# A change to a kernel

A Trainium2 kernel in raw Bass. Each change is traced through the code before it is run; then its result is given, and at the end why.

## The inputs

From the reference program:

~~~python
D_MODEL = 1024
BATCH = 1
SEQ = 256
DEPTH = 2
D_MIX = D_MODEL
GROUP_W = D_MIX // 4
HEAD_DIM = 64
GLA_HEADS = GROUP_W // HEAD_DIM
GLA_GATE_RANK = 16
GLA_GATE_NORMALIZER = 16.0
GLA_CHUNK = 64
FOX_HEADS = GROUP_W // HEAD_DIM
FOX_BLOCK = 128
SSM_HEADS = GROUP_W // HEAD_DIM
SSM_HEAD_DIM = HEAD_DIM
SSM_GROUPS = 2
SSM_STATE = 128
SSM_CONV = 4
SSM_CHUNK = 128
SSM_XBC = GROUP_W + 2 * SSM_GROUPS * SSM_STATE
SC_GROUPS = 4
SC_CONV = 3
D_FF = 2816
EPS = 1e-6
GLA_COLS = 4 * GROUP_W + GLA_GATE_RANK
FOX_COLS = 3 * GROUP_W + FOX_HEADS
SSM_COLS = GROUP_W + SSM_XBC + SSM_HEADS
SC_COLS = 3 * GROUP_W
IN_COLS = GLA_COLS + FOX_COLS + SSM_COLS + SC_COLS
NSA_HEADS = 8
NSA_KV_HEADS = 2
NSA_GROUP = NSA_HEADS // NSA_KV_HEADS
MOBA_HEADS = 8
MIX_WIDTH = (NSA_HEADS + MOBA_HEADS) * HEAD_DIM
ROT_DIM = HEAD_DIM // 4
ROPE_THETA = 500000.0
CMP_LEN = 32
CMP_STRIDE = 16
CMP_HIDDEN = 256
SLC_BLOCK = 64
SLC_TOPN = 16
WINDOW = 512
MOBA_BLOCK = 256
MOBA_TOPK = 3
def setup_inputs(seed=0):
    out = dict(first_inputs(seed))
    for name, value in second_inputs(seed + 1).items():
        if name != "x":
            out[name + "_2"] = value
    return out
def setup_inputs(seed=0):
    import zlib
    import numpy as np
    out = dict(_drawn_inputs(seed))
    spreads = {}
    factors = {'ffn1_norm': 3.231,
     'gla_b_gate': 3.86,
     'gla_norm': 8.0,
     'fox_b_forget': 2.673,
     'fox_q_norm': 6.02,
     'fox_k_norm': 7.46,
     'fox_out_norm': 4.628,
     'ssm_conv_b': 3.214,
     'ssm_norm': 4.972,
     'sc_out_norm': 5.037,
     'ffn2_norm': 5.89,
     'norm_ffn1_2': 8.0,
     'norm_mix_2': 8.0,
     'pos_ck_2': 8.0,
     'pos_cv_2': 18.985,
     'norm_ffn2_2': 8.0,
     'norm_final_2': 7.847}
    for name, (base, spread) in spreads.items():
        noise = np.random.default_rng([zlib.crc32(name.encode()), seed]).standard_normal(out[name].shape)
        drawn = base * np.exp(spread * noise) if base else spread * noise
        out[name] = jnp.asarray(drawn.astype(out[name].dtype))
    for name, factor in factors.items():
        out[name] = (out[name] * factor).astype(out[name].dtype)
    return out
~~~

## The kernel

This version passes the check below. Parts that the changes do not touch are left out, as marked.

~~~python
from contextlib import ExitStack
import numpy as np
import concourse.bass as bass
from concourse import mybir
F32 = mybir.dt.float32
F32R = mybir.dt.float32r
I32 = mybir.dt.int32
ALU = mybir.AluOpType
ACT = mybir.ActivationFunctionType
AX = mybir.AxisListType.X
P = 128
SEQ, D, FF, DEPTH = 256, 1024, 2816, 2
NT = SEQ // P
KD = D // P
GW, HD, H = 256, 64, 4
EPS = 1e-6
# ... lines 17 to 22 left out
FFN_SLOTS = 3 * STEPS
# ... lines 24 to 31 left out
N_SLOTS = DEPTH * (LAYER1 + LAYER2)
NCMP = 15
NCT = 16
MIX_W = 16640
SPARE = 8192
# ... lines 37 to 65 left out
def positions(mix):
    skips = [FFN_SLOTS + c for c in SKIPS[mix]]
    pos = [n + sum(n >= skip for skip in skips) for n in range(2 * FFN_SLOTS + mix)]
    assert pos[FFN_SLOTS + mix] % RING == 0 and (pos[-1] + 1) % RING == 0
    return pos
def columns(fields):
    at, out = 0, {}
# ... lines 73 to 84 left out
    def add(self, name, bank, by_slot=None, times=1):
# ... lines 86 to 91 left out
def ffn_turns(t, f, mixer):
# ... lines 93 to 95 left out
    end = FFN_SLOTS - 1 + f * (FFN_SLOTS + mixer)
    for T in range(NT):
        for half in range(2):
            t.add(("acc", f, T, half), 4 + 2 * T + half, by_slot=end if (T, half) == (NT - 1, 1) else None)
def out_turns(t, mixer):
    end = FFN_SLOTS + mixer - 1
    for T in range(NT):
        for half in range(2):
            t.add(("wo", T, half), 4 + 2 * T + half, by_slot=end if (T, half) == (NT - 1, 1) else None)
def first_turns():
# ... lines 106 to 109 left out
    t.add(("R", "mix"), 7)
# ... lines 111 to 127 left out
def second_turns():
# ... lines 129 to 132 left out
    t.add(("R", "mix"), 7)
# ... lines 134 to 147 left out
        for at, name, bank in ((GATES_TURNED, "gatesT", 7), (HID0_TURNED, ("hidT", 0), 7), (KC_DONE, "kc", 4), (CMP_SCORED, "cmp_s", 4),
                               (CMP_TURNED, "cmp_pt", 2), (HID1_TURNED, ("hidT", 1), 0), (VC_DONE, "vc", 1),
                               (CMP_WEIGHED, ("cmp_o", 0), 2), (CMP_WEIGHED, ("cmp_o", 1), 3)):
# ... lines 151 to 157 left out
class Layer:
    def __init__(self, l, blk):
# ... lines 160 to 164 left out
        self.deep = l + blk * DEPTH
        self.each = self.deep + 1
        self.slot0 = l * (LAYER2 if blk else LAYER1) + blk * DEPTH * LAYER1
    def bank(self, name):
        b, k, _, _ = self.turns.of[name]
        return b, self.l * self.turns.count[b] + (self.blk * DEPTH * TURNS1.count[b] + k)
    def fulls(self, name):
        b, _, k, _ = self.turns.of[name]
        return self.l * self.turns.fulls[b] + (self.blk * DEPTH * TURNS1.fulls[b] + k)
    def raw_use(self, n):
        place = self.pos[n] % RING
        per = [sum(p % RING == place for p in positions(m)) for m in (MIX1, MIX2)]
        return place, self.l * per[self.blk] + (self.blk * DEPTH * per[0] + sum(p % RING == place for p in self.pos[:n]))
# ... lines 178 to 184 left out
def build(nc, x_d, w_d, gain_d, last_gain_d, par1_d, par2_d, con_d, out_d):
    with ExitStack() as ctx:
# ... lines 187 to 193 left out
        x = sb("x", [P, NT, D])
        xs = sb("xs", [P, NT, D])
# ... lines 196 to 209 left out
        stat = sb("stat", [P, 256])
        mix = sb("mix", [P, MIX_W])
        kept = mix[:, 0:4 * SEQ].rearrange("p (s c n) -> p s c n", s=2, c=2)
# ... lines 213 to 247 left out
        def m1(name, width):
            return mix[:, M1_[name]:M1_[name] + width]
        def m2(name, width):
            return mix[:, M2_[name]:M2_[name] + width]
        s_x = [sem(f"x_loaded{half}") for half in range(2)]
        s_rest = sem("rest_of_con_loaded")
        s_con, s_par, s_gain, s_out = sem("con_loaded"), sem("par_loaded"), sem("gain_loaded"), sem("out_stored")
# ... lines 255 to 260 left out
        sq_done = sem("sq_done")
# ... lines 262 to 267 left out
        act_own, dve_own = sem("act_own"), sem("dve_own")
        sm_max = sem("sm_max")
        events = {}
        def ev(name):
            if name not in events:
                events[name] = sem(name)
            return events[name]
# ... lines 275 to 280 left out
        def wait_drained(eng, L, name):
            b, k = L.bank(name)
            eng.wait_ge(bank_read[b], k + 2)
# ... lines 284 to 287 left out
        def updated(eng, L, w, T, half):
            if w == 0:
                b, k = L.bank(("R", 0) if (T, half) == (NT - 1, 1) else ("acc", 0, T, half))
                eng.wait_ge(bank_read[b], k + 1)
            else:
                wait_drained(eng, L, ("acc", 0, T, half) if w == 1 else ("wo", T, half))
# ... lines 294 to 313 left out
            def step(self, ins):
                self.n += 1
                ins.then_inc(self.done, 1)
            def wait(self):
                self.eng.wait_ge(self.done, self.n)
            def link(self, ins):
                self.step(ins)
                self.wait()
# ... lines 322 to 325 left out
                c = (m == Q1) * 512
                return m2("qr", 1024)[:, c:c + 512]
            c = [M0, M1, M2, M3].index(m) * 512
            return m2("mr", 2048)[:, c:c + 512]
        y_sum = xs[:].rearrange("p t n -> p (t n)")[:, 0:1024]
        y_moba = xs[:].rearrange("p t n -> p (t n)")[:, 1024:2048]
        last_gain = mix[:, SPARE:SPARE + D]
        layers = [Layer(l, blk) for blk in range(2) for l in range(DEPTH)]
        behind = dict(zip(range(len(layers)), layers[1:]))
        block = ctx.enter_context(nc.Block())
        @block.sync
        def _(sp):
            def snap(value):
                return value if isinstance(value, int) else sp.snap(value)
            def load(L, n, i=0):
                place, uses = L.raw_use(n)
                slot = snap(L.slot0 + n + RING * i)
                free = snap(L.splits(L.before(n)) + RING * i)
                sp.wait_ge(split_done, free)
                sp.dma_start(raw[:, place, :], w_d[bass.ds(slot, 1)].rearrange("a p n -> (a p) n")).then_inc(s_raw[place], 16)
            def layer(l, blk):
                L = Layer(l, blk)
                mixer = MIX2 if blk else MIX1
                begun = L.deep == 0
                if begun:
                    for n in range(RING):
                        load(L, n)
                        if n < 2:
                            half = slice(n * 512, n * 512 + 512)
                            sp.dma_start(x[:, :, half], x_d[:, :, half]).then_inc(s_x[n], 16)
                with sp.Fori(0, FFN_SLOTS // RING - begun) as i:
                    for n in range(RING):
                        load(L, n, i + begun)
                row = snap(l + 0)
                done = snap(L.slot0 + RING)
                sp.wait_ge(slot_used, done)
                src, width = (par2_d, PAR2_W) if blk else (par1_d, PAR1_W)
                sp.dma_start(par[:, 0:width], src[bass.ds(row, 1)].rearrange("a p n -> (a p) n")).then_inc(s_par, 16)
                for n in range(FFN_SLOTS, FFN_SLOTS + mixer):
                    load(L, n)
                with sp.Fori(0, FFN_SLOTS // RING) as i:
                    for n in range(RING):
                        load(L, FFN_SLOTS + mixer + n, i)
                if L.deep == 2 * DEPTH - 1:
                    mixed = snap(L.slot0 + FFN_SLOTS + mixer + RING)
                    sp.wait_ge(slot_used, mixed)
                    sp.dma_start(last_gain, last_gain_d).then_inc(s_par, 16)
                row = snap(L.deep + 1)
                b, k = L.bank(("norm", 2, KD // 2 - 1))
                used = snap(k + 2)
                sp.wait_ge(bank_read[b], used)
                sp.dma_start(gain[:], gain_d[bass.ds(row, 1)].rearrange("a p n -> (a p) n")).then_inc(s_gain, 16)
            def last_uses(place):
                return (sum(p % RING == place for p in positions(MIX1)) + sum(p % RING == place for p in positions(MIX2))) * DEPTH
# ... lines 380 to 389 stand in the diff
            for place in range(RING):
                sp.wait_ge(s_raw[place], 16 * last_uses(place))
        @block.gpsimd
        def _(pool):
            def split_lo(L, n, i=0):
                place, _ = L.raw_use(n)
                pool.wait_ge(hi_done, L.slot0 + (n + 1) + RING * i)
                nc.gpsimd.tensor_tensor(wlo[:, place, :], raw[:, place, :], whi[:, place, :].bitcast(F32), ALU.subtract).then_inc(split_done, 1)
            pool.sem_inc(split_done, RING)
            for L in layers:
                mixer = MIX2 if L.blk else MIX1
                with pool.Fori(0, FFN_SLOTS // RING) as i:
                    for n in range(RING):
                        split_lo(L, n, i)
                for n in range(FFN_SLOTS, FFN_SLOTS + mixer):
                    split_lo(L, n)
                with pool.Fori(0, FFN_SLOTS // RING) as i:
                    for n in range(RING):
                        split_lo(L, FFN_SLOTS + mixer + n, i)
        @block.tensor
        def _(pe):
            def wait_slot(L, n, i=0):
                pe.wait_ge(split_done, L.splits(n) + RING * i)
            def fm_part(L, n, out, ks, w, start, stop, ready=None, wide=False):
                r = L.pos[n] % RING
                for k in ks:
                    both = turned_x(w, k)
                    if ready is not None and k % 2 == 0:
                        ready(k // 2)
                    hi, lo = whi[:, r, k * P:(k + 1) * P], wlo[:, r, k * P:(k + 1) * P]
                    if wide:
                        pe.matmul(out, hi, both.rearrange("p c n -> p (c n)"), start=start and k == 0, stop=False, skip_group_check=True)
                    else:
                        pe.matmul(out[:, 0:SEQ], hi, both[:, 0, :], start=start and k == 0, stop=False, skip_group_check=True)
                        pe.matmul(out[:, 0:SEQ], hi, both[:, 1, :], start=False, stop=False, skip_group_check=True)
                    mm = pe.matmul(out[:, 0:SEQ], lo, both[:, 0, :], start=False, stop=stop and k == KD - 1, skip_group_check=True)
                return mm
            def fm_tile(L, n, out, i=0, w=0, ready=None, midway=None, wide=False):
                wait_slot(L, n, i)
                fm_part(L, n, out, range(KD // 2), w, True, False, ready, wide)
                if midway is not None:
                    midway()
                fm_part(L, n, out, range(KD // 2, KD), w, False, True, ready, wide).then_inc(slot_used, 1)
            def head(L, w, n, first, second, wide=False):
                ready = lambda j: early_ready(pe, L, w, j)
                low, high = range(KD // 2), range(KD // 2, KD)
                wait_slot(L, n)
                fm_part(L, n, first, low, w, True, False, ready, wide)
                x_turned(L, w, 1)
                wait_slot(L, n + 1)
                fm_part(L, n + 1, second, low, w, wide, False, None, wide)
                fm_part(L, n, first, high, w, False, True, ready, wide).then_inc(slot_used, 1)
                fm_part(L, n + 1, second, high, w, False, True, None, wide).then_inc(slot_used, 1)
            def root_spread(L, w, name):
                out = claim(pe, L, name)
                pe.wait_ge(ev("root_ready"), 3 * L.deep + w + 1)
                for T in range(NT):
                    mm = pe.matmul(out[:, T * P:(T + 1) * P], stat[:, T:T + 1].to_broadcast([P, P]), ident, start=(T == 0), stop=True,
# ... lines 448 to 466 left out
            def acc_part(L, n, ahi, alo, acc, half, T, first, last):
                r = L.pos[n] % RING
                o = (claim(pe, L, acc(T, half)) if first else psum(L, acc(T, half)))[:]
# ... lines 470 to 473 left out
                if last and (T, half) != (NT - 1, 1):
                    full(L, acc(T, half), mm)
                return mm
            def acc_slot(L, n, ahi, alo, acc, first=False, i=0):
                wait_slot(L, n, i)
                for half in range(2):
                    for T in range(NT):
                        mm = acc_part(L, n, ahi, alo, acc, half, T, first, False)
                mm.then_inc(slot_used, 1)
            def tail(L, slots, acc, next_norm):
                last = slots[-1][0]
                for half in range(2):
                    for n, ahi, alo, inputs_ready in slots:
# ... lines 487 to 489 left out
                        for T in range(NT):
                            mm = acc_part(L, n, ahi, alo, acc, half, T, False, n == last)
# ... lines 492 to 495 left out
            def last_tail(L, slots, acc):
                last = slots[-1][0]
                for n, ahi, alo, inputs_ready in slots:
                    inputs_ready()
                    wait_slot(L, n)
                    for half in range(2):
                        acc_part(L, n, ahi, alo, acc, half, 0, False, n == last)
                for half in range(2):
                    for n, ahi, alo, _ in slots:
                        mm = acc_part(L, n, ahi, alo, acc, half, NT - 1, False, n == last)
# ... lines 506 to 519 left out
            def ffn(L, f, next_norm):
                base = f * (FFN_SLOTS + (MIX2 if L.blk else MIX1))
                steps0 = (2 * L.deep + f) * STEPS
                accs = lambda T, half: ("acc", f, T, half)
# ... lines 524 to 556 left out
            half_rows = lambda h: slice(HD * h, HD * h + HD)
# ... lines 558 to 578 left out
            def early_tile(L, c, n, out):
                if c in (2, 3):
                    fm_tile(L, n, out, w=1, midway=(lambda: root_spread(L, 1, ("R", "mix"))) if c == 2 else None)
                else:
                    fm_tile(L, n, out, ready=(lambda j: wait_drained(pe, L, ("norm", 1, j))) if c == 4 else None)
            def first_mixer(L):
# ... lines 585 to 594 left out
                def gate_logits():
                    out = claim(pe, L, "gla_z")
                    pe.wait_ge(s_par, 16 * L.deep + 16)
# ... lines 598 to 621 left out
                def segments(heads):
# ... lines 623 to 627 left out
                    for h in heads:
                        rows = slice(32 * h, 32 * h + 4)
                        pe.matmul(out[h][:, 0:SEQ], DL[rows, 0:P], DR[rows, :], start=False, stop=False, skip_group_check=True)
                    for h in heads:
                        rows = slice(32 * h, 32 * h + 4)
# ... lines 633 to 659 left out
                def pair_scores(t):
# ... lines 661 to 666 left out
                    for T, cols in ((0, slice(0, P)), (1, slice(P, 3 * P))):
                        for e in range(2):
                            rows = half_rows(e)
                            pe.matmul(out[e][:, cols], fT[rows, 0, t, T * P:(T + 1) * P], fT[rows, 1, t, 0:(T + 1) * P], start=False, stop=False, skip_group_check=True)
                    for T, cols in ((0, slice(0, P)), (1, slice(P, 3 * P))):
                        for e in range(2):
                            h = 2 * t + e
                            rows = slice(32 * h, 32 * h + 4)
                            mm = pe.matmul(out[e][:, cols], FL[rows, T * P:(T + 1) * P], FR[rows, 0:(T + 1) * P], start=False, stop=(T == 1), skip_group_check=True)
# ... lines 676 to 700 left out
                def gla_scores():
                    out = [claim(pe, L, f"gla_att{e}") for e in range(2)]
                    wait_drained(pe, L, ("ip", GQ))
                    for T in range(NT):
                        for t in range(2):
                            c, tok = (2 * T + t) * P, slice(t * SEQ + T * P, t * SEQ + (T + 1) * P)
# ... lines 707 to 745 left out
                for c in range(2, MIX1):
# ... lines 747 to 777 left out
                    if c == 18:
                        for i, name in enumerate(("fox_rq", "fox_rk")):
# ... lines 780 to 810 left out
            def second_mixer(L):
# ... lines 812 to 822 left out
                def compress(c, s, n, out):
# ... lines 824 to 827 left out
                    for k in range(NCT // CMP_SLOTS):
                        step = s * (NCT // CMP_SLOTS) + k
                        hi, lo = whi[:, r, k * 256:(k + 1) * 256], wlo[:, r, k * 256:(k + 1) * 256]
                        block = slice((c * NCT + step) * 2 * NCMP, (c * NCT + step + 1) * 2 * NCMP)
# ... lines 832 to 840 left out
                def pair_scores(p):
# ... lines 842 to 853 left out
                    for h in range(2):
                        rows = slice(HD * h, HD * h + HD)
                        pe.matmul(out[h][:, 0:P], q[rows, 0:P], k[rows, 0:P], start=False, stop=False, skip_group_check=True)
                    for h in range(2):
                        rows = slice(HD * h, HD * h + HD)
# ... lines 859 to 933 left out
                for c in range(2, MIX2):
# ... lines 935 to 960 left out
                    if c == KC_DONE:
                        pe.wait_ge(s_par, 16 * L.deep + 16)
# ... lines 963 to 975 left out
            for at, L in enumerate(layers):
# ... lines 977 to 980 left out
        def _(act):
# ... lines 982 to 986 left out
            def squares(L, w, half):
                for T in range(NT):
                    updated(act, L, w, T, half)
                    h = slice(half * 512, half * 512 + 512)
                    c = P + NT * half + T
                    nc.scalar.activation(xs[:, T, h], x[:, T, h], ACT.Square, scale=D ** -0.5,
                                     accum_out=stat[:, c:c + 1]).then_inc(sq_done, 1)
            def upper_x(L, w, half):
                for j in (2 * half, 2 * half + 1):
                    wait_full(act, L, ("norm", w, j))
                    for c in range(2):
                        k = 2 * j + c
                        nc.scalar.activation(turned_x(w, k)[:, 0, :], psum(L, ("norm", w, j))[:, c * SEQ:(c + 1) * SEQ], ACT.Copy,
                                             scale=gain_of(L, w, k)).then_inc(thi_done, 1)
# ... lines 1001 to 1019 left out
            def normalised(L):
                root_kept(L, ("R", "mix"))
# ... lines 1022 to 1032 left out
                def step(s, j, between, behind, i=0, at=None):
                    c = s * SEQ if at is None else at
                    act.wait_ge(rooted_done, steps0 + (j + 1) + 2 * i)
                    nc.scalar.activation(kept[:, s, 0, :], tiles[s][:, 0, 0:SEQ], ACT.Silu).then_inc(sg_done, 1)
                    for n in between:
                        split_hi(L, base + n, i)
                    act.wait_ge(hf_done, steps0 + (j + 1) + 2 * i)
                    nc.scalar.copy(hhi[:, c:c + SEQ], tiles[s][:, 1, 0:SEQ]).then_inc(hhi_done, 1)
                    for n in behind:
                        split_hi(L, base + n, i)
# ... lines 1043 to 1056 left out
            def first_mixer(L, own):
                xbcs = m1("xbcs", 6 * SEQ).rearrange("p (t n) -> p t n", t=6)
                def take(name, dst, src, func=ACT.Copy):
# ... lines 1060 to 1066 left out
                def with_squares(name, copy, square, done, source, scale=1.0):
                    wait_full(act, L, name)
                    nc.scalar.activation(square, source, ACT.Square).then_inc(done, 1)
                    drained(L, name, nc.scalar.activation(copy, source, ACT.Copy, scale=scale))
# ... lines 1071 to 1073 left out
                def pair_exps(t):
                    act.wait_ge(sm_max, L.l * 2 + (t + 1))
                    for e in range(2):
                        S, pr = psum(L, ("s", t, e)), m1("P", 1536)[:, (2 * t + e) * 384:(2 * t + e + 1) * 384]
                        for T, cols in ((0, slice(0, P)), (1, slice(P, 3 * P))):
                            f = T * 4 + t * 2 + e
                            ins = nc.scalar.activation(pr[:, cols], S[:, cols], ACT.Exp, bias=m1("nm", 8)[:, f:f + 1], accum_out=m1("rowsum", 8)[:, f:f + 1])
# ... lines 1081 to 1084 left out
                act.wait_ge(s_par, 16 * L.deep + 16)
                normalised(L)
                for c in range(MIX1):
# ... lines 1088 to 1119 left out
                    if c == 30:
                        wait_full(act, L, "gla_o")
                        nc.scalar.activation(m1("sq", 1024)[:, 0:512], psum(L, "gla_o")[:], ACT.Square).then_inc(ev("gla_squares"), 1)
# ... lines 1123 to 1135 left out
                    if c == 14:
                        wait_drained(act, L, "gla_z")
                        gb = m1("gates", 1536)[:, 1024:1536]
                        nc.scalar.activation(m1("eb", 512), gb, ACT.Exp, scale=-1.0 / 16)
                        nc.scalar.activation(m1("enb", 512), gb, ACT.Exp, scale=1.0 / 16).then_inc(ev("gla_exp"), 1)
                    if c in SCORED1:
                        pair_exps(SCORED1[c])
                    if c == 23:
                        wait_drained(act, L, "ssd_y")
                        nc.scalar.activation(m1("sq", 1024)[:, 0:512], m1("Y", 1536)[:, 0:512], ACT.Square).then_inc(ev("ssd_squares"), 1)
                    if c == 30:
                        wait_drained(act, L, ("ip", DB))
                        nc.scalar.activation(m1("sq", 1024)[:, 512:1024], m1("dy", 512), ACT.Square).then_inc(ev("sc_squares"), 1)
# ... lines 1149 to 1152 left out
            def second_mixer(L, own):
# ... lines 1154 to 1157 left out
                def taken(m):
# ... lines 1159 to 1170 left out
                    elif m == GATES:
                        drained(L, ("ip", m), nc.scalar.activation(m2("gex", SEQ)[0:HD, :], out[0:HD, 0:SEQ], ACT.Exp, scale=-1.0))
                    else:
                        drained(L, ("ip", m), nc.scalar.copy(keep[m], out[:]))
                def pair_exps(p):
                    act.wait_ge(sm_max, DEPTH * 2 + L.l * PAIRS + (p + 1))
                    for h in range(2):
                        S = psum(L, ("s", p, h))
                        pr = m2("P", 1536)[:, (p % 2 * 2 + h) * 384:(p % 2 * 2 + h + 1) * 384]
                        for T, cols in ((0, slice(0, P)), (1, slice(P, 3 * P))):
                            f = p % 2 * 4 + T * 2 + h
                            ins = nc.scalar.activation(pr[:, cols], S[:, cols], ACT.Exp, bias=m2("nm", 8)[:, f:f + 1],
                                                       accum_out=m2("rowsum", 8)[:, f:f + 1])
# ... lines 1184 to 1186 left out
                def hidden_exp(c):
                    act.wait_ge(ev(f"gelu_in{c}"), L.one)
                    part = lambda ap: ap.rearrange("p (t n) -> p t n", n=32)[:, :, 0:2 * NCMP]
                    nc.scalar.activation(part(psum(L, ("hidT", c))[:, 128:192]), part(m2("hu", 128)[:, c * 64:c * 64 + 64]), ACT.Exp,
                                         scale=-2.0 * 0.044715 * (2.0 / np.pi) ** 0.5).then_inc(ev(f"gelu_e{c}"), 1)
                for c in range(MIX2):
                    if c - 1 in WEIGHED:
                        p = WEIGHED[c - 1]
                        wait_full(act, L, ("o", p))
                        nc.scalar.copy(m2("R", 256), psum(L, ("o", p))[:, SEQ:2 * SEQ]).then_inc(ev("r_copied"), 1)
                    for m in TAKEN.get(c, ()):
                        taken(m)
                    if c >= AHEAD:
                        split_hi(L, FFN_SLOTS + c + AHEAD)
                    if c in SCORED:
                        pair_exps(SCORED[c])
                    if c in (12, 13):
                        b = c - 12
                        act.wait_ge(ev(f"blk{b}"), L.one)
                        nc.scalar.copy(hhi[:, b * 480:(b + 1) * 480], m2("blk", 960)[:, b * 480:(b + 1) * 480]).then_inc(ev(f"blk_hi{b}"), 1)
                    if c - 1 == HID0_TURNED:
                        hidden_exp(0)
                    if c - 1 == HID1_TURNED:
                        hidden_exp(1)
                    if c - 1 == CMP_SCORED:
                        wait_drained(act, L, "cmp_s")
                        nc.scalar.activation(m2("cs", 256), m2("cs", 256), ACT.Exp, scale=SCALE).then_inc(ev("cmp_exp"), 1)
                    if c - 1 == CMP_TURNED:
                        wait_full(act, L, "cmp_pt")
                        drained(L, "cmp_pt", nc.scalar.copy(m2("cpT", 256), psum(L, "cmp_pt")[:, 0:256]))
                    if c == 28:
                        act.wait_ge(slot_used, L.slot0 + (FFN_SLOTS + LAST[MV1] + 1 + RING))
                        wait_drained(act, L, ("o", 9))
                        upper(0, 4, y_moba[:, 0:512])
                    if c == 30:
                        wait_drained(act, L, ("o", 11))
                        upper(1, 6, y_moba[:, 512:1024])
                    if c - 1 == CMP_WEIGHED:
                        for j in range(2):
                            act.wait_ge(ev("y_summed"), L.l * 2 + (j + 1))
                            upper(2 + j, 2 * j, psum(L, ("cmp_o", j))[:])
            nc.scalar.dma_start(ident, con_d[:, 0:P]).then_inc(s_con, 16)
            nc.scalar.dma_start(gain[:], gain_d[0]).then_inc(s_gain, 16)
            nc.scalar.preload_act_table_set("silu_and_others")
            split_hi(layers[0], 0)
            own = Own(act, act_own)
            for at, L in enumerate(layers):
                mixer = MIX2 if L.blk else MIX1
                norm(L, 0, (1, 2, 3) if at == 0 else (AHEAD - 1,))
                ffn(L, 0)
                norm(L, 1, (FFN_SLOTS + AHEAD - 1,))
                (first_mixer, second_mixer)[L.blk](L, own)
                nc.scalar.preload_act_table_set("silu_and_others")
                norm(L, 2, ())
                ffn(L, 1, at not in behind)
            for T in range(NT):
                for half in range(2):
# ... lines 1244 to 1253 stand in the diff
                v, vh, t = (sums[:, c:c + n] for c in (32, 64, 96))
                own.step(dve.tensor_scalar(v, sums[:, 0:n], 1.0 / count, EPS, ALU.mult, ALU.add))
                own.step(dve.tensor_scalar(vh, sums[:, 0:n], -0.5 / count, -0.5 * EPS, ALU.mult, ALU.add))
                own.wait()
                own.link(dve.tensor_scalar(t.bitcast(I32), v.bitcast(I32), 1, None, ALU.logical_shift_right))
                own.link(dve.tensor_scalar(out.bitcast(I32), t.bitcast(I32), -1.0, float(0x5f3759df), ALU.mult, ALU.add))
                for step in range(3):
                    own.link(dve.tensor_tensor(t, vh, out, ALU.mult))
                    own.link(dve.tensor_tensor(t, t, out, ALU.mult))
                    if step < 2 or after is None:
                        ins = dve.scalar_tensor_tensor(out, t, 1.5, out, ALU.add, ALU.mult)
                    else:
                        own.link(dve.scalar_tensor_tensor(v, t, 1.5, out, ALU.add, ALU.mult))
                        ins = dve.tensor_tensor(out, v, after, ALU.mult)
                    if step < 2:
                        own.link(ins)
                return ins
            def roots(own, squares_done, ready):
                dve.wait_ge(sq_done, squares_done)
                zero, v, t, vh = (bank[7][:, 2 * i:2 * i + NT] for i in range(4))
                y = stat[:, 0:NT]
                own.link(dve.memset(zero, 0.0))
                for T in range(NT):
                    own.step(dve.scalar_tensor_tensor(v[:, T:T + 1], zero[:, 0:1], stat[:, P + T:P + T + 1], stat[:, P + NT + T:P + NT + T + 1],
                                                      ALU.add, ALU.add))
                own.wait()
                own.link(dve.tensor_scalar(v, v, EPS, None, ALU.add))
                own.step(dve.tensor_scalar(vh, v, -0.5, None, ALU.mult))
                own.link(dve.tensor_scalar(t.bitcast(I32), v.bitcast(I32), 1, None, ALU.logical_shift_right))
                own.link(dve.tensor_scalar(y.bitcast(I32), t.bitcast(I32), -1.0, float(0x5f3759df), ALU.mult, ALU.add))
                for step in range(3):
                    own.link(dve.tensor_tensor(t, vh, y, ALU.mult))
                    own.link(dve.tensor_tensor(t, t, y, ALU.mult))
                    if step < 2:
                        own.link(dve.scalar_tensor_tensor(y, t, 1.5, y, ALU.add, ALU.mult))
                dve.scalar_tensor_tensor(y, t, 1.5, y, ALU.add, ALU.mult).then_inc(ready, 1)
            def lower_x(L, w, half):
                for j in (2 * half, 2 * half + 1):
                    dve.wait_ge(thi_done, 28 * L.deep + ((0, 8, 20)[w] + 2 * j + 2))
                    for c in range(2):
                        k = 2 * j + c
                        xhi, xlo = (turned_x(w, k)[:, i, :] for i in range(2))
                        ins = dve.scalar_tensor_tensor(xlo, psum(L, ("norm", w, j))[:, c * SEQ:(c + 1) * SEQ], gain_of(L, w, k),
                                                       xhi.bitcast(F32), ALU.mult, ALU.subtract)
                    if w == 1:
                        ins.then_inc(ev("early_lower"), 1)
                    else:
                        drained(L, ("norm", w, j), ins)
            def add_to_x(L, name, factor, half, tiles=range(NT)):
                for T in tiles:
                    wait_full(dve, L, name(T, half))
                    part = x[:, T, half * 512:(half + 1) * 512]
                    drained(L, name(T, half), dve.scalar_tensor_tensor(part, psum(L, name(T, half))[:], factor, part, ALU.mult, ALU.add))
            def norm(L, own, w, added=None):
                for half in range(2):
                    if added is not None:
                        add_to_x(*added, half)
                    lower_x(L, w, half)
                roots(own, L.deep * (6 * NT) + (w + 1) * 2 * NT, ev("root_ready"))
            def normalised(L):
                wait_drained(dve, L, ("R", "mix"))
# ... lines 1315 to 1335 left out
                def step(s, j, up, i=0, at=None, wide=True):
                    c = s * SEQ if at is None else at
                    both, gate, h = tiles[s][:, :, 0:SEQ], kept[:, s, 0, :], tiles[s][:, 1, 0:SEQ]
                    if wide:
                        dve.wait_ge(lower_done, (2 * L.deep + f) * (STEPS - 1) + (j + 1) + 2 * i)
                        dve.tensor_tensor(both, both, kept[:, s], ALU.add).then_inc(summed, 1)
                        dve.wait_ge(summed, (2 * L.deep + f) * (STEPS - 1) + (j + 1) + 2 * i)
                    else:
                        dve.wait_ge(slot_used, L.slot0 + (base + up + 1 + RING) + RING * i)
                    if j == 0:
                        wait_drained(dve, L, ("R", f))
                    dve.tensor_tensor(both, both, root[:].unsqueeze(1).to_broadcast([P, 2, SEQ]), ALU.mult).then_inc(rooted_done, 1)
                    dve.wait_ge(sg_done, steps0 + (j + 1) + 2 * i)
                    dve.tensor_tensor(h, gate, h, ALU.mult).then_inc(hf_done, 1)
                    dve.wait_ge(hhi_done, steps0 + (j + 1) + 2 * i)
                    dve.tensor_tensor(hlo[:, c:c + SEQ], h, hhi[:, c:c + SEQ].bitcast(F32), ALU.subtract).then_inc(bank_read[2 * s + 1], 1)
# ... lines 1352 to 1365 left out
            def convolve(own, dst, src, weights, taps):
                for k in reversed(range(taps)):
                    back = taps - 1 - k
                    for t, d in enumerate(dst):
# ... lines 1370 to 1381 left out
            def first_mixer(L, own):
# ... lines 1383 to 1386 left out
                dve.wait_ge(s_par, 16 * L.deep + 16)
# ... lines 1388 to 1437 left out
                def rows_ended():
# ... lines 1439 to 1443 left out
                    for i, name in enumerate(("FR", "DL", "DR", "FL")):
# ... lines 1445 to 1456 left out
                def decayed(h):
                    g, part = h // 2, slice(h * 384, (h + 1) * 384)
# ... lines 1459 to 1464 left out
                def normal(name, i):
                    wait_full(dve, L, name)
                    gain_of_head = p1(("fqg", "fkg")[i])
                    part = slice(i * 512, (i + 1) * 512)
# ... lines 1469 to 1498 left out
                def scaled(b):
                    wait_full(dve, L, f"{b}_r")
                    out = psum(L, f"{b}_r")
                    for t in range(2):
                        part, g = slice(t * SEQ, (t + 1) * SEQ), GAIN_AT[b] + t
# ... lines 1504 to 1537 left out
                for c in range(MIX1):
# ... lines 1539 to 1591 left out
                    if c == 28:
# ... lines 1593 to 1597 left out
                        acc = m1("fT", 1024)[:, 512:1024]
                        drained(L, ("ip", DV), convolve(own, [acc[:, t * SEQ:(t + 1) * SEQ] for t in range(2)], [out[:, t * SEQ:(t + 1) * SEQ] for t in range(2)],
# ... lines 1600 to 1622 left out
            def second_mixer(L, own):
                two = lambda ap: ap.rearrange("p (t n) -> p t n", t=2)
                dve.wait_ge(s_par, 16 * L.deep + 16)
# ... lines 1626 to 1640 left out
                def pair_kept(p):
                    kind, r = pair_of(p)
                    f = slice(p % 2 * 4, p % 2 * 4 + 4)
# ... lines 1644 to 1694 left out
                def block_remainders(c):
                    dve.wait_ge(ev(f"blk_hi{c}"), L.one)
                    part = slice(c * 480, (c + 1) * 480)
# ... lines 1698 to 1729 left out
                for c in range(MIX2):
# ... lines 1731 to 1757 left out
                    if c - 1 == HID1_TURNED:
                        gelu(1)
                    if c - 1 == KC_DONE:
                        wait_full(dve, L, "kc")
                        drained(L, "kc", dve.tensor_tensor(m2("kc", 32).rearrange("p (g n) -> p g n", g=2)[:, :, 0:NCMP],
                                                           psum(L, "kc")[:, 0:2 * NCMP].rearrange("p (g n) -> p g n", g=2),
                                                           bc(c_("half").unsqueeze(2), [P, 2, NCMP]), ALU.mult))
                    if c - 1 == CMP_SCORED:
                        wait_full(dve, L, "cmp_s")
                        s3 = psum(L, "cmp_s")[:, 0:256].rearrange("p (g n) -> p g n", n=16)
                        own.link(dve.tensor_reduce(cmx, s3, AX, ALU.max))
                        own.link(dve.tensor_scalar(cmx, cmx, NEG / 10, None, ALU.max))
                        drained(L, "cmp_s", dve.tensor_tensor(cs.rearrange("p (g n) -> p g n", n=16), s3, bc(cmx.unsqueeze(2), [P, 16, 16]), ALU.subtract))
                    if c - 2 == CMP_SCORED:
                        dve.wait_ge(ev("cmp_exp"), L.one)
                        own.link(dve.tensor_reduce(csum, cs.rearrange("p (g n) -> p g n", n=16), AX, ALU.add))
                        own.link(dve.tensor_scalar(csum, csum, 1.0, None, ALU.max))
                        own.link(dve.reciprocal(csum, csum))
                        by_head = lambda ap: ap.rearrange("p (t r g) -> p t r g", t=NT, r=4)
                        own.link(dve.tensor_tensor(by_head(cfac), by_head(csum), g4[:, :, 0:8].rearrange("p t (g r) -> p t r g", g=2), ALU.mult))
                        c3 = cs.rearrange("p (g n) -> p g n", n=16)
                        dve.tensor_tensor(c3, c3, bc(cfac.unsqueeze(2), [P, 16, 16]), ALU.mult).then_inc(ev("cmp_probs"), 1)
                    if c in (20, 22):
                        wait_drained(dve, L, ("o", 7))
                        at = slice((c - 20) * 256, (c - 20) * 256 + 512)
                        own.step(dve.tensor_tensor(y_sum[:, at], y_sum[:, at], m2("ywin", 1024)[:, at], ALU.add))
                    if c == 28:
                        remainders_of_y(0, 4, y_moba[:, 0:512]).then_inc(ev("y_split"), 1)
                    if c == 30:
                        remainders_of_y(1, 6, y_moba[:, 512:1024]).then_inc(ev("y_split"), 1)
                    if c - 1 == VC_DONE:
                        wait_full(dve, L, "vc")
                        drained(L, "vc", dve.tensor_tensor(m2("vcd", 512).rearrange("p (g n) -> p g n", g=8), bc(psum(L, "vc")[:, 0:HD].unsqueeze(1), [P, 8, HD]),
                                                           bc(c_("own").unsqueeze(2), [P, 8, HD]), ALU.mult))
                    if c - 1 == CMP_WEIGHED:
                        for j in range(2):
                            wait_full(dve, L, ("cmp_o", j))
                            own.wait()
                            out = psum(L, ("cmp_o", j))
                            dve.tensor_tensor(out[:], out[:], y_sum[:, j * 512:(j + 1) * 512], ALU.add).then_inc(ev("y_summed"), 1)
                        for j in range(2):
                            out = psum(L, ("cmp_o", j))
                            drained(L, ("cmp_o", j), remainders_of_y(2 + j, 2 * j, out[:]))
            dve.memset(ones[:], 1.0).then_inc(ones_set, 1)
            for b in range(8):
                dve.sem_inc(bank_read[b], 1)
            dve.wait_ge(s_con, 16)
            own = Own(dve, dve_own)
            norm(layers[0], own, 0)
            for at, L in enumerate(layers):
                ffn(L, 0)
                norm(L, own, 1, (L, lambda T, half: ("acc", 0, T, half), 0.5))
                (first_mixer, second_mixer)[L.blk](L, own)
                norm(L, own, 2, (L, lambda T, half: ("wo", T, half), 1.0))
                ffn(L, 1)
# ... lines 1813 to 1840 stand in the diff
        con[:, CON[name][0]:CON[name][1]] = value
    p, c = np.arange(P)[:, None], np.arange(P)[None, :]
    put("ident", p == c)
    put("negq", np.where(c <= p, 0, NEG))
    put("negT", np.where(c >= p, 0, NEG))
    put("glam", (c >= p) & (c // HD == p // HD))
    put("greset", np.arange(2 * SEQ)[None, :] % HD != 0)
    sel = np.zeros((P, 9), np.float32)
    e = [np.arange(P) % 32 == i for i in range(4)]
    sel[:, 0] = np.where(e[0] | e[1], -1, 1)
    for at, picks in ((1, ((0, 0, 1), (1, -1, 0))), (3, ((2, 0, 1), (3, -1, 0))), (5, ((2, 1, 0), (3, 0, 1))), (7, ((0, 1, 0), (1, 0, 1)))):
        for row, factor, shift in picks:
            sel[e[row], at], sel[e[row], at + 1] = factor, shift
    put("sel", sel)
    put("half", p // HD == np.arange(2)[None, :])
    put("own", p // 16 == np.arange(8)[None, :])
    n, T = np.arange(16)[None, None, None, :], np.arange(NT)[None, :, None, None]
    seen = np.broadcast_to((n < NCMP) & (16 * n + 31 <= T * P + p[:, :, None, None]), (P, NT, 8, 16))
    put("cmpmask", np.where(seen, 0, NEG).reshape(P, 256))
    inv_freq = np.power(np.float32(500000.0), -(np.arange(0, 16, 2, dtype=np.float32) / np.float32(16)))
    angle = np.arange(SEQ, dtype=np.float32)[:, None] * inv_freq[None, :]
    cos, sin, turn = np.ones((P, SEQ), np.float32), np.zeros((P, SEQ), np.float32), np.zeros((P, P), np.float32)
    for q in range(P):
        d = q % HD
        if d < 16:
            cos[q], sin[q] = np.cos(angle[:, d % 8]), np.sin(angle[:, d % 8])
            turn[q + 8 if d < 8 else q - 8, q] = -1 if d < 8 else 1
    put("ropeC", np.concatenate([SCALE * cos, cos], axis=1))
    put("ropeS", np.concatenate([SCALE * sin, sin], axis=1))
    put("ropeR", turn)
    return con
def rows_tiles(w):
    return w.reshape(-1, P, w.shape[1]).transpose(1, 0, 2)
def fm_slot(w):
    return rows_tiles(w).reshape(P, -1)
def tm_slots(w):
    return [rows_tiles(w[half * 512:(half + 1) * 512]).reshape(P, -1) for half in range(2)]
def ffn_slots(gate, up, down):
    out = []
    for i in range(STEPS):
        out += [fm_slot(gate[:, i * P:(i + 1) * P]), fm_slot(up[:, i * P:(i + 1) * P])]
        if 1 <= i < STEPS - 2:
            out.append(down[(i - 1) * P:i * P])
    return out + [down[i * P:(i + 1) * P] for i in range(STEPS - 3, STEPS)]
def scattered(columns):
    out = np.zeros((D, P), np.float32)
    for at, col in columns:
        out[:, at:at + col.shape[1]] = col
    return out
def first_mixer_slots(w_in, w_out):
    names = ["a_q", "a_k", "a_v", "a_g", "a_lr", "b_q", "b_k", "b_v", "b_f", "c_z", "c_xbc", "c_dt", "d_b", "d_c", "d_v"]
    widths = [GW] * 4 + [16] + [GW] * 3 + [H] + [GW, 3 * GW, H] + [GW] * 3
    part = dict(zip(names, np.split(w_in, np.cumsum(widths)[:-1], axis=1)))
    fm = lambda w: [fm_slot(w[:, 0:P]), fm_slot(w[:, P:2 * P])]
    rows = []
# ... lines 1896 to 1905 left out
def second_mixer_slots(w_in, w_ck1, w_cv1, w_out):
    q, kv, gates, moba = np.split(w_in, [512, 1280, 1304], axis=1)
    q = q.reshape(D, 2, 4, HD)
    k_cmp, v_cmp, k_slc, v_slc, k_win, v_win = (kv[:, i * P:(i + 1) * P] for i in range(6))
    fm = lambda w: fm_slot(np.ascontiguousarray(w))
    by_branch = gates.reshape(D, 8, 3).transpose(0, 2, 1).reshape(D, 24)
    heads = [fm(q[:, :, r].reshape(D, P)) for r in range(4)]
# ... lines 1913 to 1921 left out
def stream(a):
    out = []
    for l in range(DEPTH):
# ... lines 1925 to 1927 left out
    for l in range(DEPTH):
# ... lines 1929 to 1964 left out
def kernel(**inputs):
# ... lines 1966 to 1968 left out
    gains = [a[n][l] for l in range(DEPTH) for n in ("ffn1_norm", "mix_norm", "ffn2_norm")]
    gains += [a[n][l] for l in range(DEPTH) for n in ("norm_ffn1_2", "norm_mix_2", "norm_ffn2_2")]
    arrays = {
        "x": np.ascontiguousarray(a["x"][0].reshape(NT, P, D).transpose(1, 0, 2)),
        "w": stream(a),
        "gain": np.concatenate([np.stack(gains).reshape(2 * DEPTH, 3 * KD, P).transpose(0, 2, 1),
                                np.zeros((1, P, 3 * KD), np.float32)]),
        "last_gain": np.ascontiguousarray(replicated(a["norm_final_2"])),
        "par1": np.stack([first_parameters(a, l) for l in range(DEPTH)]),
        "par2": np.stack([second_parameters(a, l) for l in range(DEPTH)]),
# ... lines 1979 to 1982 left out
    out_d = nc.dram_tensor("out_0_dram", (P, NT, D), F32, kind="ExternalOutput").ap()
    build(nc, *args, out_d)
    result = run_bass_kernel_spmd(nc, [{f"in_{n}_dram": v for n, v in arrays.items()}], core_ids=[0])
    return np.asarray(result.results[0]["out_0_dram"]).transpose(1, 0, 2).reshape(1, SEQ, D)
~~~

## The check

Each version is built for the chip and then run in the instruction-level simulator with its race detector on. The run must end, and the outputs must be finite and agree with the reference within bounds. A version can fail by a data race, a semaphore race, a deadlock, NaN or inf, wrong values, a read of memory that it has not written, or a refusal by the build. The simulator fills memory that was never written with NaN and refuses most reads of bytes that still belong to an earlier tile. The race detector takes semaphore waits and drains, with what follows from them, as order. Queue order serves between TensorE's matmuls and transposes, except in the row-tile case below; on another engine it does not order a compute instruction's write after an earlier compute instruction's read, whatever the distance. It also counts as data races, when nothing orders them, two engines on one PSUM bank and 32-partition quadrant, reads included; two matmuls from different row tiles of one tiling mode into one bank and quadrant; and two Pool instructions in which different Q7 cores both read or both write the same 16 partitions, the cores being counted from each operand's start partition. A wait on an engine's compute instruction covers its earlier compute instructions. Most reads of SBUF or PSUM bytes last written under another tensor's name are refused, padding included.

## Change 1, to the kernel above

~~~diff
--- before.py
+++ after.py
@@ -380,10 +380,10 @@
             for blk in range(2):
                 for l in range(DEPTH):
                     layer(l, blk)
-            for T in range(NT):
+            for at, T in enumerate(reversed(range(NT))):
                 for half in range(2):
                     cols = slice(half * 512, half * 512 + 512)
-                    sp.wait_ge(ev(("left_ready", "right_ready")[half]), T + 1)
+                    sp.wait_ge(ev(("left_ready", "right_ready")[half]), at + 1)
                     sp.dma_start(out_d[:, T, cols], xs[:, T, cols]).then_inc(s_out, 16)
             sp.wait_ge(s_out, 2 * NT * 16)
             sp.wait_ge(s_gain, 16 * (2 * DEPTH + 1))
@@ -1244,10 +1244,10 @@
                     end = layers[-1]
                     wait_drained(act, end, ("acc", 1, T, half))
                     h, c = slice(half * 512, half * 512 + 512), P + NT * half + T
-                    nc.scalar.activation(xs[:, T, h], x[:, T, h], ACT.Square, scale=D ** -0.5, accum_out=stat[:, c:c + 1]).then_inc(sq_done, 1)
-                act.wait_ge(ev("last_root"), T + 1)
-                cols = slice(512, D)
-                nc.scalar.activation(xs[:, T, cols], xs[:, T, cols], ACT.Copy, scale=stat[:, T:T + 1]).then_inc(ev("right_ready"), 1)
+                    nc.scalar.activation(mix[:, 4096 + 512 * (2 * T + half):4608 + 512 * (2 * T + half)], x[:, T, h], ACT.Square, scale=D ** -0.5, accum_out=stat[:, c:c + 1]).then_inc(sq_done, 1)
+            act.wait_ge(ev("last_root"), 1)
+            for T in reversed(range(NT)):
+                nc.scalar.activation(xs[:, T, 512:D], xs[:, T, 512:D], ACT.Copy, scale=stat[:, T:T + 1]).then_inc(ev("right_ready"), 1)
         @block.vector
         def _(dve):
             def inverse_root(own, out, sums, n, count, after=None):
@@ -1813,28 +1813,30 @@
                 if at in behind:
                     norm(behind[at], own, 0, (L, lambda T, half: ("acc", 1, T, half), 0.5))
             end = layers[-1]
+            dve.wait_ge(s_par, 16 * 2 * DEPTH + 16)
+            acc = lambda T, half: ("acc", 1, T, half)
             for T in range(NT):
                 for half in range(2):
-                    add_to_x(end, lambda T, half: ("acc", 1, T, half), 0.5, half, (T,))
-                dve.wait_ge(s_par, 16 * 2 * DEPTH + 16)
-                for half in range(2):
-                    dve.wait_ge(sq_done, 2 * DEPTH * 6 * NT + 2 * T + half + 1)
+                    add_to_x(end, acc, 0.5, half, (T,))
                     cols = slice(half * 512, half * 512 + 512)
+                    wait_drained(dve, end, acc(T, half))
                     own.step(dve.tensor_tensor(xs[:, T, cols], x[:, T, cols], last_gain[:, cols], ALU.mult))
-                v, t, vh = (stat[:, 8 * i + 8:8 * i + 9] for i in range(3))
-                y = stat[:, T:T + 1]
-                own.link(dve.scalar_tensor_tensor(v, stat[:, P + T:P + T + 1], EPS, stat[:, P + NT + T:P + NT + T + 1], ALU.add, ALU.add))
-                own.step(dve.tensor_scalar(vh, v, -0.5, None, ALU.mult))
-                own.link(dve.tensor_scalar(t.bitcast(I32), v.bitcast(I32), 1, None, ALU.logical_shift_right))
-                own.link(dve.tensor_scalar(y.bitcast(I32), t.bitcast(I32), -1.0, float(0x5f3759df), ALU.mult, ALU.add))
-                for step in range(3):
-                    own.link(dve.scalar_tensor_tensor(t, y, vh, y, ALU.mult, ALU.mult))
-                    if step < 2:
-                        own.link(dve.scalar_tensor_tensor(y, t, 1.5, y, ALU.add, ALU.mult))
-                dve.scalar_tensor_tensor(y, t, 1.5, y, ALU.add, ALU.mult).then_inc(ev("last_root"), 1)
-                dve.wait_ge(ev("last_root"), T + 1)
-                cols = slice(0, 512)
-                dve.tensor_scalar(xs[:, T, cols], xs[:, T, cols], y, None, ALU.mult).then_inc(ev("left_ready"), 1)
+            dve.wait_ge(sq_done, 2 * DEPTH * 6 * NT + 2 * NT)
+            v, t, vh = (stat[:, 8 * i + 8:8 * i + 8 + NT] for i in range(3))
+            y = stat[:, 0:NT]
+            own.link(dve.scalar_tensor_tensor(v, stat[:, P:P + NT], EPS, stat[:, P + NT:P + 2 * NT], ALU.add, ALU.add))
+            own.step(dve.tensor_scalar(vh, v, -0.5, None, ALU.mult))
+            own.link(dve.tensor_scalar(t.bitcast(I32), v.bitcast(I32), 1, None, ALU.logical_shift_right))
+            own.link(dve.tensor_scalar(y.bitcast(I32), t.bitcast(I32), -1.0, float(0x5f3759df), ALU.mult, ALU.add))
+            for step in range(3):
+                own.link(dve.tensor_tensor(t, y, vh, ALU.mult))
+                own.link(dve.tensor_tensor(t, t, y, ALU.mult))
+                if step < 2:
+                    own.link(dve.scalar_tensor_tensor(y, t, 1.5, y, ALU.add, ALU.mult))
+            dve.scalar_tensor_tensor(y, t, 1.5, y, ALU.add, ALU.mult).then_inc(ev("last_root"), 1)
+            dve.wait_ge(ev("last_root"), 1)
+            for T in reversed(range(NT)):
+                dve.tensor_scalar(xs[:, T, 0:512], xs[:, T, 0:512], stat[:, T:T + 1], None, ALU.mult).then_inc(ev("left_ready"), 1)
 def constants():
     con = np.zeros((P, CON_W), np.float32)
     def put(name, value):
~~~

### Trace

1. The hunks in order.
 - SP: the four stores go T = 1 first, with `ev(...) >= at + 1`. They touch `xs`, `out_d`, `left_ready`, `right_ready` and `s_out`.
 - ACT: the final Square now writes `mix[:, 4096 + 512*(2T+half) : +512]` instead of `xs`. All four run before one wait `last_root >= 1`, then the right halves are scaled for T = 1, 0.
 - DVE: `s_par` is waited for before the adds. Each add is followed by `wait_drained` and the gain multiply into `xs`. One `sq_done` wait replaces four. The root runs on two columns (`stat` 0:2, 8:10, 16:18, 24:26), and the left halves are scaled for T = 1, 0.

2. Stores. DVE issues `left_ready` for T=1, then T=0. SP waits 1 and stores `xs[:, 1, 0:512]`, and later waits 2 and stores `xs[:, 0, 0:512]`. ACT's `right_ready` follows the same order. Each semaphore has one incrementing engine. A first count can come only from T=1, since ScalarE and VectorE queues are strict FIFO. `s_out` still reaches 2\*2\*16 = 64. The order matches on both sides.

3. The new Square destination. The columns run 4096:4608 (T=0, half 0), 4608:5120, 5120:5632 and 5632:6144. `MIX_W = 16640`, so they are in bounds. `kept` is 0:1024 and `last_gain` is 8192:9216, so neither overlaps. Nothing printed reads the result; only `accum_out` is used.

4. Are older readers of `mix` 4096:6144 done by then? The last second mixer put its buffers there. ACT first passes `wait_drained(act, end, ("acc", 1, 0, 0))`. That count comes from DVE's add, and the add waits for PE to fill that accumulator. PE's turn comes after its mixer and second-FFN tile matmuls. DVE's own mixer reads precede the add. ACT's earlier mixer accesses are behind values PE consumed, so the chain returns to ACT through semaphores and not merely through its queue. Pool touches only `raw`, `whi` and `wlo`.

5. Can PE still be reading something in that range while ACT squares T=0? `last_tail` finishes T=0 for every slot, then does T = NT-1, so PE is indeed still reading `ahi`/`alo` when the first Square runs. The printed FFN step writes `hhi[:, c:c+SEQ]` and `hlo`, under names separate from `mix`. The second mixer also uses `hhi` as a copy destination while reading `mix` (`hhi[:, b*480:...]` from `m2("blk", 960)`). The allocation lines and the last tail's operands are left out. Printed lines show no overlap, and `turned_x` is no longer needed by then because all gate and up tiles precede the tail.

6. `xs` with the Square gone from it. The removed waits are DVE's `sq_done` per half, which ordered its `xs` write after ACT's Square into the same bytes. That Square now goes elsewhere. Does any older ACT write of `xs` remain unordered? `squares(L, 2, half)` wrote all of `xs`; for the last layer `roots` waited for `3*12 + 3*4 = 48` increments, which is every one of them. PE readers of `x` in the norm come before the accumulators that `wait_full` awaits in `add_to_x`. In the passing version ACT wrote `xs[:, 0]` at this same stage of the tail. No access is left open.

7. DVE read after its own write. `add_to_x` writes `x[:, T, cols]` and increments `bank_read` through `drained`; the next instruction reads `x`. The Trainium skill's VectorE page says that the DRAIN does not make such a read safe. The new `wait_drained(dve, end, acc(T, half))` waits for `k + 2` on bank 4 + 2T + half: bank 4 for the first trip, bank 7 for the last. The builder of counts incremented each bank once at the start, and `drained` brings it to `k + 2`; ACT relies on the same number. The line closes the hazard.

8. The moved `s_par` wait. Four parameter loads give 64 and `last_gain` gives 80; the wait is 16\*4 + 16 = 80. SP issues `last_gain` after `slot_used >= slot0 + FFN_SLOTS + mixer + RING`, a PE count that precedes the last accumulators. PE's final tail needs no final add from DVE. No cycle forms, and a total of 80 cannot be met without all five transfers.

9. `sq_done`. Four layers times three norms times four Squares is 48; the last four make 52. The wait is 2\*2\*12 + 2\*2 = 52. ACT's four need only DVE's four adds, issued before this wait. ACT no longer waits for `last_root` between T=0 and T=1, so DVE holding its root until both tiles are squared does not block it.

10. Root shape. Accumulators sit at `c = 128 + 2*half + T`, so `stat[:, 128:130]` holds half 0 for T=0,1 and `stat[:, 130:132]` half 1. Their sum plus EPS is right per T. The scratch slices 8:10, 16:18 and 24:26 are disjoint, and all operands start on partition 0. The bitcast shift and subtraction match the form in `roots`.

11. Root order and values. `vh` is stepped and the shift's link waits for both. The two `tensor_tensor` form `-0.5*v*y*y`, each linked, and the update `(t + 1.5)*y` is linked except the last, which increments `last_root`. Does overwriting `stat[:, 0:2]` collide with PE's `root_spread`? Those reads precede the accumulators DVE awaited.

12. Scaling. DVE itself waits `last_root >= 1` before reading `stat[:, T:T+1]`. The four gain multiplies were counted by `own.step`, and the first `own.link` waits for them. ACT's wait on `last_root` covers those earlier DVE writes of `xs[:, T, 512:D]`. Left and right halves are disjoint, and each store waits for its own half. With one increment the threshold 1 is unambiguous.

13. PSUM. ACT's final instructions use SBUF only; DVE's adds touch an accumulator bank after its full count, as before. Local names `acc`, `v`, `t` and `y` shadow nothing used later.

14. Weighing. No fault was found. The riskiest new access is ACT's Square into `mix[:, 4096:4608]` during PE's T=1 tail; `wait_drained(act, end, ("acc", 1, T, half))` orders it after the old readers, and `hhi`/`hlo` carry another name. The forecast is that the check will be passed, with the unseen allocations as the remaining doubt.

Verdict before the run: it passes the check (chance of passing: 90 in 100).

### Result

The version passed the check. It also gave the right result on a Trainium2 chip.

## Why change 1 passed

A near version failed with a data race:

~~~text
RaceCondition: Single-core race (core 0)
READ(x) without proper synchronization with prior op WRITE(x) which is DVE instruction #1752, but this READ is only synchronized with DVE instructions through #1751.
Prior Instruction I-14055 : DVE TensorScalarPtr wait:S[bank_full4]>=50 out=[dt.float32@x_set:[[2048, 128], [1, 512]]] in=[dt.float32@twin2_set:[[1024, 128], [1, 512]], 0.5, dt.float32@x_set:[[2048, 128], [1, 512]]] op0=AluOpType.mult reverse0=False op1=AluOpType.add reverse1=False apply_transpose=False is_tensor_scalar_addr=False is_scalar_tensor_tensor=True is_tensor_tensor_scan=False negate_second_output=False  update:S[bank_read4]++1
[cut]
~~~

From that version to this one:

~~~diff
--- before.py
+++ after.py
@@ -1245,5 +1245,5 @@
                     wait_drained(act, end, ("acc", 1, T, half))
                     h, c = slice(half * 512, half * 512 + 512), P + NT * half + T
-                    nc.scalar.activation(mix[:, 4096:4608], x[:, T, h], ACT.Square, scale=D ** -0.5, accum_out=stat[:, c:c + 1]).then_inc(sq_done, 1)
+                    nc.scalar.activation(mix[:, 4096 + 512 * (2 * T + half):4608 + 512 * (2 * T + half)], x[:, T, h], ACT.Square, scale=D ** -0.5, accum_out=stat[:, c:c + 1]).then_inc(sq_done, 1)
             act.wait_ge(ev("last_root"), 1)
             for T in reversed(range(NT)):
@@ -1819,9 +1819,7 @@
                 for half in range(2):
                     add_to_x(end, acc, 0.5, half, (T,))
-                    if T == NT - 1:
-                        cols = slice(half * 512, half * 512 + 512)
-                        own.step(dve.tensor_tensor(xs[:, T, cols], x[:, T, cols], last_gain[:, cols], ALU.mult))
-                if T == 0:
-                    own.step(dve.tensor_tensor(xs[:, T, :], x[:, T, :], last_gain, ALU.mult))
+                    cols = slice(half * 512, half * 512 + 512)
+                    wait_drained(dve, end, acc(T, half))
+                    own.step(dve.tensor_tensor(xs[:, T, cols], x[:, T, cols], last_gain[:, cols], ALU.mult))
             dve.wait_ge(sq_done, 2 * DEPTH * 6 * NT + 2 * NT)
             v, t, vh = (stat[:, 8 * i + 8:8 * i + 8 + NT] for i in range(3))
~~~

The weak place is the gain multiply, which on DVE reads `x[:, T, cols]` directly after `add_to_x` wrote it. In the kernel before the change, `dve.wait_ge(sq_done, 2 * DEPTH * 6 * NT + 2 * T + half + 1)` protected this read: ACT's Square had itself passed `wait_drained`, so the add was known complete. The change removes that per-half wait and puts `wait_drained(dve, end, acc(T, half))` in its place. It waits for the `bank_read` count that the add itself increments.

The near version lacked that line. Its message names as prior write DVE instruction #1752, I-14055, which waits `bank_full4` and updates `bank_read4`: the T=0, half 0 add into `x`. The read was ordered only through #1751. The reader is cut; likely it is DVE's `dve.tensor_tensor(xs[:, T, :], x[:, T, :], last_gain, ALU.mult)`, since ACT's Squares keep their waits.

The deciding rule, which the message applies and the Trainium skill's VectorE page states, is that queue order does not cover a DVE read after a DVE write. The page adds that one intervening DVE op removed staleness in its measurement, and the half 1 add stands between here. The near version's other reads directly follow their adds; no chip run of it is shown.

The other hunk's separate `mix` columns have no failure shown.

The trace in hindsight. The forecast was right. Step 7 decided it: it found the DVE read after its own write, recounted banks 4 to 7 and closed it with `wait_drained`. Recounts hold: 80 for `s_par`, 48 and 52 for `sq_done`, 64 for `s_out`, columns 4096 to 6144. Step 14 ranked the Square into `mix` as riskiest; the near run's message names the `x` read. Step 6 lists the removed `sq_done` waits only for `xs`, without their second role of ordering the `x` read. Steps 4, 5 and 8 rested on the left-out `M2_` layout, allocations and tail operands; the pass settles for the simulator that no checked race arose there, and the separate chip run gave the right result.

To carry over. When a restructuring removes a cross-engine wait, check whether that wait also ordered a VectorE read after VectorE's own write, and find the completion wait that now does.
